# A change to a kernel

A Trainium2 kernel in Tile for eight cores. Each change is traced through the code before it is run; then its result is given, and at the end why.

## The inputs

From the reference program:

~~~python
D_MODEL = 1024
BATCH = 1
SEQ = 512
DEPTH = 1
N_META = 16
BLOCK_Q = 128
DIFF_HEADS = 8
DIFF_HEAD_DIM = 64
DIFF_V_DIM = 2 * DIFF_HEAD_DIM
DIFF_QK = DIFF_HEADS * 2 * DIFF_HEAD_DIM
DIFF_WIDTH = DIFF_HEADS * DIFF_V_DIM
SB_HEADS = 16
SB_HEAD_DIM = 64
SB_WIDTH = SB_HEADS * SB_HEAD_DIM
IN_SIZES = [DIFF_QK, DIFF_QK, DIFF_WIDTH, DIFF_WIDTH,
            SB_WIDTH, SB_WIDTH, SB_WIDTH, SB_WIDTH,
            D_MODEL, D_MODEL]
IN_OFFSETS = [int(v) for v in np.cumsum(IN_SIZES)[:-1]]
N_IN = int(sum(IN_SIZES))
DN_ALPHA = (2.0 * DEPTH) ** 0.25
DN_BETA = (8.0 * DEPTH) ** -0.25
LN_EPS = 1e-5
RMS_EPS = 1e-5
kernel_name = 'hybrid_diffattn_stickbreaking_gated_merge'
_drawn_inputs = setup_float32
def setup_float32(seed: int = 0) -> dict:
    key = jax.random.key(0)
    ks = jax.random.split(key, 14)
    f32 = jnp.float32
    x = jax.random.normal(ks[0], (BATCH, SEQ, D_MODEL), f32)
    meta_tokens = jax.random.normal(ks[1], (N_META, D_MODEL), f32)
    emb_ln_g = 1.0 + 0.02 * jax.random.normal(ks[2], (D_MODEL,), f32)
    emb_ln_b = 0.02 * jax.random.normal(ks[3], (D_MODEL,), f32)
    col_scale = np.concatenate([np.full((n,), DN_BETA if i in (2, 6) else 1.0, np.float32)
                                for i, n in enumerate(IN_SIZES)])
    w_in = jax.random.normal(ks[4], (DEPTH, D_MODEL, N_IN), f32) * (D_MODEL ** -0.5) * jnp.asarray(col_scale)
    b_gate = 0.01 * jax.random.normal(ks[5], (DEPTH, 2, D_MODEL), f32)
    diff_lambda = 0.1 * jax.random.normal(ks[6], (DEPTH, 4, DIFF_HEAD_DIM), f32)
    diff_subln_g = 1.0 + 0.02 * jax.random.normal(ks[7], (DEPTH, DIFF_V_DIM), f32)
    w_br_diff = jax.random.normal(ks[8], (DEPTH, DIFF_WIDTH, D_MODEL), f32) * (DIFF_WIDTH ** -0.5) * DN_BETA
    w_br_sb = jax.random.normal(ks[9], (DEPTH, SB_WIDTH, D_MODEL), f32) * (SB_WIDTH ** -0.5) * DN_BETA
    w_out = jax.random.normal(ks[10], (DEPTH, D_MODEL, D_MODEL), f32) * (D_MODEL ** -0.5) * DN_BETA
    ln_g = 1.0 + 0.02 * jax.random.normal(ks[11], (DEPTH, D_MODEL), f32)
    ln_b = 0.02 * jax.random.normal(ks[12], (DEPTH, D_MODEL), f32)
    return {'x': x, 'meta_tokens': meta_tokens, 'emb_ln_g': emb_ln_g, 'emb_ln_b': emb_ln_b,
            'w_in': w_in, 'b_gate': b_gate, 'diff_lambda': diff_lambda, 'diff_subln_g': diff_subln_g,
            'w_br_diff': w_br_diff, 'w_br_sb': w_br_sb, 'w_out': w_out, 'ln_g': ln_g, 'ln_b': ln_b}
def setup_float32(seed=0):
    import zlib
    import numpy as np
    out = dict(_drawn_inputs(seed))
    spreads = {}
    factors = {'meta_tokens': 4.293,
     'emb_ln_g': 2.765,
     'emb_ln_b': 2.734,
     'b_gate': 34.679,
     'diff_lambda': 5.519,
     'diff_subln_g': 34.807,
     'ln_g': 7.984,
     'ln_b': 8.168}
    for name, (base, spread) in spreads.items():
        noise = np.random.default_rng([zlib.crc32(name.encode()), seed]).standard_normal(out[name].shape)
        drawn = base * np.exp(spread * noise) if base else spread * noise
        out[name] = __import__('jax').numpy.asarray(drawn.astype(out[name].dtype))
    for name, factor in factors.items():
        out[name] = (out[name] * factor).astype(out[name].dtype)
    return out
def setup_inputs():
    return {k: jnp.asarray(v).astype(jnp.bfloat16) for k, v in setup_float32(0).items()}
~~~

## The kernel

This version passes the check below.

~~~python
import numpy as np
import ml_dtypes
from concourse import mybir, bass
from concourse.libnrt import PhysicalAddress
from concourse.replica_groups import get_dma_mask_from_physical, logical_to_physical_core_id
AF = mybir.ActivationFunctionType
ALU = mybir.AluOpType
bf = mybir.dt.bfloat16
f32 = mybir.dt.float32
f32r = mybir.dt.float32r
EPS = 1e-5
ALPHA = 2.0 ** 0.25
NEG = -1e30
GROUPS = [list(range(8))]
Q0 = [max(0, 128 * j - 16) for j in range(5)]
NC = [512 - q for q in Q0]
OFF = [0, 512, 912, 1184, 1328]
def input_shard_spec():
    return {}
def _consts():
    p = np.arange(128)
    ident = np.eye(128, dtype=np.float32)
    negtri = -(p[:, None] >= p[None, :]).astype(np.float32)
    c = np.arange(144)
    mask = np.where(p[:, None] < c[None, :], 0.0, NEG).astype(np.float32)
    grp = 0.125 * (p[:, None] // 8 == p[None, :] // 8).astype(np.float32)
    blob = np.concatenate([ident, negtri, mask, grp], axis=1).astype(ml_dtypes.bfloat16)
    same = (p[:, None] % 64 == p[None, :] % 64).astype(np.float32)
    sign = np.where(p < 64, 0.5, -0.5).astype(np.float32)
    fold = np.concatenate([0.5 * same, same * sign[:, None], ident], axis=1).astype(np.float32)
    slopes = 2.0 ** (-8.0 * np.arange(1, 9) / 8)
    alibi = (slopes[:, None] * np.arange(528)[None, :]).astype(np.float32)
    return blob, fold, alibi
def gather_route(node, to, frm):
    d = logical_to_physical_core_id(to, node, trn_type="TRN2")
    f = logical_to_physical_core_id(frm, node, trn_type="TRN2")
    return PhysicalAddress.from_phys(d), get_dma_mask_from_physical(f, d)
def kernel(tc, ins, outs):
    nc = tc.nc
    out = outs[0]
    x = ins["x"]
    pid = nc.partition_id()
    blob_h, fold_h, alibi_h = _consts()
    blob_d = nc.inline_tensor(blob_h, name="cblob")
    fold_d = nc.inline_tensor(fold_h, name="cfold")
    alibi_d = nc.inline_tensor(alibi_h, name="calibi")
    import contextlib
    es = contextlib.ExitStack()
    ET = mybir.EngineType
    with es:
        es.enter_context(nc.allow_non_contiguous_dma(reason="column blocks"))
        sb = es.enter_context(tc.sbuf_pool(name="sb", bufs=1))
        wk = es.enter_context(tc.sbuf_pool(name="wk", bufs=3))
        w2 = es.enter_context(tc.sbuf_pool(name="w2", bufs=2))
        sm = es.enter_context(tc.sbuf_pool(name="sm", bufs=8))
        pp = es.enter_context(tc.psum_pool(name="pp", bufs=8))
        def pt():
            return pp.tile([128, 512], f32, name="p")
        def ptb():
            return pp.tile([128, 1024], bf, name="p")
        xt = [sb.tile([128, 1024], bf, name=f"x{j}") for j in range(4)]
        x4 = sb.tile([128, 128], bf, name="x4")
        blob = sb.tile([128, 528], bf, name="blob")
        rows = sb.tile([16, 128], bf, name="rows")
        rows2 = sb.tile([3, 128], bf, name="rows2")
        nc.gpsimd.dma_start(out=xt[0][0:16, :], in_=ins["meta_tokens"][:, :])
        nc.sync.dma_start(out=xt[1][:, :], in_=x[0, 112:240, :])
        nc.scalar.dma_start(out=xt[0][16:128, :], in_=x[0, 0:112, :])
        nc.sync.dma_start(out=xt[2][:, :], in_=x[0, 240:368, :])
        nc.scalar.dma_start(out=xt[3][:, :], in_=x[0, 368:496, :])
        nc.sync.dma_start(out=x4[:], in_=x[0, 496:512, :].rearrange("r (k p) -> (r k) p", p=128))
        nc.gpsimd.dma_start(out=blob[:], in_=blob_d[:, :])
        nc.gpsimd.dma_start(out=rows[0:8, :], in_=ins["emb_ln_g"].rearrange("(k p) -> k p", p=128))
        nc.gpsimd.dma_start(out=rows[8:16, :], in_=ins["emb_ln_b"].rearrange("(k p) -> k p", p=128))
        ident = blob[:, 0:128]
        maskneg = blob[:, 256:400]
        wv_ = ins["w_in"][0].rearrange("(k p) (b c) -> p k b c", p=128, b=10)
        wblk = {}
        def load_w(b):
            t = sb.tile([128, 8, 128], bf, name=f"w{b}")
            nc.sync.dma_start(out=t[:], in_=wv_[:, :, b, bass.ds(pid * 128, 128)])
            wblk[b] = t
        load_w(4)
        load_w(5)
        load_w(0)
        load_w(1)
        wvt = sb.tile([128, 8, 2, 128], bf, name="wvt")
        nc.sync.dma_start(out=wvt[:, :, 1, :], in_=wv_[:, :, 6, bass.ds(pid * 128, 128)])
        nc.sync.dma_start(out=wvt[:, :, 0, :], in_=wv_[:, :, 2, bass.ds(pid * 128, 128)])
        nc.sync.dma_start(out=rows2[0:1, :], in_=ins["diff_subln_g"][:, :])
        nc.sync.dma_start(out=rows2[1:3, :], in_=ins["b_gate"][0, :, bass.ds(pid * 128, 128)])
        Bt = sb.tile([128, 528], f32, name="Bt")
        nc.sync.dma_start(out=Bt[:], in_=alibi_d[bass.ds(pid, 1), :].to_broadcast([128, 528]))
        lp = sb.tile([128, 4, 64], bf, name="lp")
        nc.sync.dma_start(out=lp[:], in_=ins["diff_lambda"][0:1].to_broadcast([128, 4, 64]))
        load_w(3)
        load_w(7)
        fold = sb.tile([128, 384], f32, name="fold")
        nc.sync.dma_start(out=fold[:], in_=fold_d[:, :])
        xr = sb.tile([128, 512], bf, name="xr")
        rowg = {}
        for nm in ("emb_ln_g", "emb_ln_b", "ln_g", "ln_b"):
            rowg[nm] = sb.tile([128, 512], bf, name="r" + nm)
        for h in range(2):
            hs = slice(64 * h, 64 * h + 64)
            cs = slice(512 * h, 512 * h + 512)
            nc.sync.dma_start(out=xr[hs, :], in_=x[0, bass.ds(pid * 64, 64), cs])
            for nm in rowg:
                v = ins[nm] if len(ins[nm].shape) == 1 else ins[nm][0]
                nc.sync.dma_start(out=rowg[nm][hs, :], in_=v[cs].partition_broadcast(64))
        load_w(8)
        load_w(9)
        wtail = {}
        for nm in ("w_br_sb", "w_br_diff", "w_out"):
            t = sb.tile([128, 8, 1024], bf, name="t" + nm)
            wtail[nm] = t
        def load_tail(nm):
            src = ins[nm][0].rearrange("(k p) c -> p k c", p=128)
            for hh in range(2):
                nc.sync.dma_start(out=wtail[nm][:, 4 * hh:4 * hh + 4, :], in_=src[:, 4 * hh:4 * hh + 4, :])
        load_tail("w_br_sb")
        load_tail("w_br_diff")
        load_tail("w_out")
        hT = sb.tile([128, 8, 528], bf, name="hT")
        mhalf = sb.tile([128, 1], f32, name="mhalf")
        m1 = sb.tile([128, 128], f32, name="m1")
        grp = sb.tile([128, 128], f32, name="grp")
        negtri = sb.tile([128, 128], f32r, name="negtri")
        negones = sb.tile([128, 128], f32r, name="negones")
        def rsqrt_pool(dst, src, n=128, neg=False):
            e = sm.tile([128, 1], f32, name="rsq")
            nc.gpsimd.tensor_scalar(e[:n], src, -1.0 if neg else 1.0, EPS, op0=ALU.mult, op1=ALU.add)
            nc.gpsimd.tensor_tensor(dst, e[:n], mhalf[:n], op=ALU.pow)
        warm = sb.tile([128, 512], bf, name="warm")
        nc.vector.memset(warm[:], 0.0)
        wact = sb.tile([128, 1], bf, name="wact")
        es.enter_context(tc.manual_schedule(engines={ET.DVE, ET.Activation, ET.Pool, ET.PE}))
        if True:
            nc.gpsimd.memset(mhalf[:], -0.5)
            nc.gpsimd.memset(m1[:], -1.0)
            nc.gpsimd.tensor_copy(negones[:], m1[:])
            nc.scalar.activation(wact[:], warm[:, 0:1], AF.Softplus)
            wp = pt()
            mean, rstd = {}, {}
            junk = sb.tile([128, 1024], bf, name="junk")
            def stats_dve(j, between=None):
                st = sm.tile([128, 2, 6], f32, name="st")
                nc.vector.bn_stats(st[:, 0, :], xt[j][:, 0:512])
                nc.vector.bn_stats(st[:, 1, :], xt[j][:, 512:1024])
                if between:
                    between()
                mv = sm.tile([128, 2], f32, name="mv")
                nc.vector.bn_aggr(mv[:], st[:].rearrange("p a b -> p (a b)"))
                mean[j] = mv[:, 0:1]
                rstd[j] = sm.tile([128, 1], f32, name="rs")
                rsqrt_pool(rstd[j][:], mv[:, 1:2])
            asum = {}
            def stats_act(j):
                asum[j] = sm.tile([128, 2], f32, name="as")
                nc.scalar.activation(junk[:], xt[j][:], AF.Identity, scale=1.0 / 1024, accum_out=asum[j][:, 0:1])
                nc.scalar.activation(junk[:], xt[j][:], AF.Square, scale=1.0 / 32, accum_out=asum[j][:, 1:2])
            def stats_fin(j):
                m2 = asum[j]
                nv = sm.tile([128, 1], f32, name="nv")
                nc.vector.scalar_tensor_tensor(nv[:], m2[:, 0:1], m2[:, 0:1], m2[:, 1:2], op0=ALU.mult, op1=ALU.subtract)
                mean[j] = m2[:, 0:1]
                rstd[j] = sm.tile([128, 1], f32, name="rs")
                rsqrt_pool(rstd[j][:], nv[:], neg=True)
            xh = {}
            def apply(j):
                xh[j] = sb.tile([128, 1024], bf, name=f"xh{j}")
                nc.vector.tensor_scalar(xh[j][:], xt[j][:], mean[j], rstd[j][:], op0=ALU.subtract, op1=ALU.mult)
            tp = {}
            BK = [(0, 0), (1, 0), (0, 1), (1, 1), (0, 2), (1, 2), (0, 3), (1, 3)]
            def warmup(n):
                for _ in range(n):
                    nc.tensor.matmul(wp[:], lhsT=warm[:, 0:128], rhs=warm[:], start=True, stop=True)
            def transp(j):
                g = j // 2
                if g not in tp:
                    tp[g] = (ptb(), ptb())
                for k in range(8):
                    b, o = BK[k]
                    o = 256 * o + 128 * (j % 2)
                    nc.tensor.transpose(tp[g][b][:, o:o + 128], xh[j][:, 128 * k:128 * k + 128], ident)
            def evac(g, k):
                b, o = BK[k]
                src = tp[g][b][:, 256 * o:256 * o + 256]
                dst = hT[:, k, 256 * g:256 * g + 256]
                if b == 1:
                    nc.scalar.activation(dst, src, AF.Identity, bias=cols[:, 8 + k:9 + k], scale=cols[:, k:k + 1])
                else:
                    nc.vector.tensor_scalar(dst, src, cols[:, k:k + 1], cols[:, 8 + k:9 + k], op0=ALU.mult, op1=ALU.add)
            warmup(14)
            stats_act(0)
            stats_dve(1)
            stats_act(3)
            stats_dve(2)
            apply(1)
            transp(1)
            warmup(3)
            stats_fin(0)
            nc.gpsimd.tensor_copy(grp[:], blob[:, 400:528])
            apply(2)
            transp(2)
            misc = ptb()
            rowp = misc[:, 0:16]
            nc.tensor.transpose(rowp, rows[:, :], ident[:16, :16])
            st4 = sm.tile([128, 6], f32, name="st4")
            mv4 = sm.tile([128, 2], f32, name="mv4")
            nc.vector.bn_stats(st4[:], x4[:])
            nc.vector.bn_aggr(mv4[:], st4[:])
            apply(0)
            transp(0)
            stats_fin(3)
            cols = sb.tile([128, 16], f32, name="cols")
            nc.vector.tensor_copy(cols[:], rowp)
            nc.vector.scalar_tensor_tensor(mv4[:, 1:2], mv4[:, 0:1], mv4[:, 0:1], mv4[:, 1:2], op0=ALU.mult, op1=ALU.add)
            ps4 = wp[:, 0:2]
            nc.tensor.matmul(ps4, lhsT=grp[:], rhs=mv4[:], start=True, stop=True)
            def projT(w, pieces, dst_ps, ks=range(8)):
                for (c0, c1, d) in pieces:
                    for k in ks:
                        nc.tensor.matmul(dst_ps[:, d:d + c1 - c0], lhsT=w[:, k, :], rhs=hT[:, k, c0:c1], start=(k == 0), stop=(k == 7))
            QF, KF, KC = (16, 528, 0), (0, 512, 0), (512, 528, 0)
            pq = pt()
            evac(0, 0)
            evac(0, 1)
            apply(3)
            for k in range(2, 8):
                evac(0, k)
            projT(wblk[4], [(16, 256, 0)], pq, range(4))
            transp(3)
            projT(wblk[4], [(16, 256, 0)], pq, range(4, 8))
            m4 = sm.tile([128, 2], f32, name="m4")
            nc.vector.tensor_copy(m4[:], ps4)
            nv4 = sm.tile([128, 1], f32, name="nv4")
            nc.vector.scalar_tensor_tensor(nv4[:], m4[:, 0:1], m4[:, 0:1], m4[:, 1:2], op0=ALU.mult, op1=ALU.subtract)
            rs4 = sm.tile([128, 1], f32, name="rs4")
            rsqrt_pool(rs4[:], nv4[:], neg=True)
            for k in range(6):
                evac(1, k)
            pk, pk2 = pt(), pt()
            projT(wblk[5], [(0, 256, 0)], pk)
            xh4 = sb.tile([128, 128], bf, name="xh4")
            nc.vector.tensor_scalar(xh4[:], x4[:], m4[:, 0:1], rs4[:], op0=ALU.subtract, op1=ALU.mult)
            for k in (6, 7):
                evac(1, k)
            tp4 = misc[:, 128:256]
            t4 = sb.tile([128, 16, 8], f32, name="t4")
            projT(wblk[4], [(256, 512, 240)], pq)
            nc.tensor.transpose(tp4, xh4[:], ident)
            nc.vector.tensor_tensor(t4[:], tp4.rearrange("p (r k) -> p r k", k=8), cols[:, 0:8].unsqueeze(1).to_broadcast([128, 16, 8]), op=ALU.mult)
            nc.vector.tensor_tensor(hT[:, :, 512:528].rearrange("p k r -> p r k"), t4[:], cols[:, 8:16].unsqueeze(1).to_broadcast([128, 16, 8]), op=ALU.add)
            projT(wblk[5], [(256, 512, 256)], pk)
            nc.gpsimd.tensor_copy(negtri[:], blob[:, 128:256])
            projT(wblk[4], [(512, 528, 496)], pq)
            projT(wblk[5], [KC], pk2)
        qd = sb.tile([128, 512], f32r, name="qd")
        kd = sb.tile([128, 528], f32r, name="kd")
        pqd = pt()
        projT(wblk[0], [QF], pqd)
        qs = sb.tile([128, 512], f32r, name="qs")
        ks = sb.tile([128, 640], f32r, name="ks")
        nc.gpsimd.tensor_scalar(ks[:, 528:640], m1[:, 0:112], 0.0, None, op0=ALU.mult)
        nc.vector.tensor_copy(ks[:, 0:512], pk[:])
        nc.scalar.activation(qs[:], pq[:], AF.Copy, scale=0.125)
        nc.vector.tensor_copy(ks[:, 512:528], pk2[:, 0:16])
        nc.gpsimd.affine_select(out=Bt[:, 384:528], in_=Bt[:, 384:528], pattern=[[-1, 144]],
                                compare_op=ALU.is_ge, fill=NEG, base=16, channel_multiplier=1)
        oa = [sb.tile([128, 8, 256], bf, name=f"oa{q}") for q in range(2)]
        for q in range(2):
            nc.gpsimd.memset(oa[q][:], 0.0)
        identr = sb.tile([128, 128], f32r, name="identr")
        nc.gpsimd.tensor_copy(identr[:], ident)
        nc.vector.tensor_scalar(qd[:], pqd[:], 0.125, None, op0=ALU.mult)
        zt = [[None, None] for _ in range(3)]
        def zcols(j, h, c0=0, c1=None):
            c1 = NC[j] if c1 is None else c1
            base = OFF[j] - OFF[2] if j >= 2 else 0
            return zt[min(j, 2)][h][:, base + c0:base + c1]
        spt = sb.tile([128, 2, 1344], f32r, name="spt")
        aT = sb.tile([128, 2, 1344], bf, name="aT")
        G = {3: spt[:, :, OFF[4]:OFF[4] + 16]}
        for j in (0, 1, 2):
            G[j] = sb.tile([128, 2, NC[j + 1]], f32r, name=f"G{j}")
        def sums(j):
            if j in (1, 2, 3):
                src = spt[:, :, OFF[j]:OFF[j] + NC[j]]
                nc.gpsimd.tensor_copy(G[j - 1][:, :, 0:128], src[:, :, 0:128])
                nc.vector.tensor_tensor(G[j - 1][:, :, 128:NC[j]], src[:, :, 128:NC[j]], G[j][:, :, :], op=ALU.add)
        SO, SN, JS = [0, 512, 912], [512, 400, 432], [(0,), (1,), (4, 3, 2)]
        for i in (2, 1, 0):
            zt[i] = [pt(), pt()]
            for j in JS[i]:
                for h in range(2):
                    hs = slice(64 * h, 64 * h + 64)
                    nc.tensor.matmul(zcols(j, h), lhsT=ks[hs, 128 * j:128 * j + 128], rhs=qs[hs, Q0[j]:512],
                                     start=(j in (0, 1, 4)), stop=False, skip_group_check=True)
            for j in JS[i]:
                for h in range(2):
                    m = maskneg[:, 16:144] if j == 0 else maskneg[:, 0:min(144, NC[j])]
                    nc.tensor.matmul(zcols(j, h, 0, m.shape[1]), lhsT=ident, rhs=m, start=False, stop=False, skip_group_check=True)
            for h in range(2):
                nc.scalar.activation(spt[:, h, SO[i]:SO[i] + SN[i]], zt[i][h][:, 0:SN[i]], AF.Softplus)
            for j in JS[i]:
                sums(j)
        pk = pt()
        projT(wblk[1], [KF], pk)
        nc.vector.tensor_copy(kd[:, 0:512], pk[:])
        pk2 = pt()
        projT(wblk[1], [KC], pk2)
        nc.vector.tensor_copy(kd[:, 512:528], pk2[:, 0:16])
        def prefix(i):
            for j in JS[i]:
                for h in range(2):
                    nc.tensor.matmul(zcols(j, h), lhsT=negtri[:], rhs=spt[:, h, OFF[j]:OFF[j] + NC[j]],
                                     start=False, stop=(j == 4), skip_group_check=True)
            for j in JS[i]:
                if j < 4:
                    for h in range(2):
                        nc.tensor.matmul(zcols(j, h, 128 if j else 112), lhsT=negones[:], rhs=G[j][:, h, :],
                                         start=False, stop=True, skip_group_check=True)
            for h in range(2):
                nc.scalar.activation(aT[:, h, SO[i]:SO[i] + SN[i]], zt[i][h][:, 0:SN[i]], AF.Exp)
        vt = sb.tile([128, 5, 256], bf, name="vt")
        vd, vs = vt[:, :, 0:128], vt[:, :, 128:256]
        def values(j, eng):
            p = pt()
            for k in range(8):
                nc.tensor.matmul(p[:, 0:256], lhsT=hT[:, k, 128 * j:128 * j + 128], rhs=wvt[:, k, :, :].rearrange("p a b -> p (a b)"),
                                 start=(k == 0), stop=(k == 7))
            if eng is nc.scalar:
                nc.scalar.copy(vt[:, j, :], p[:, 0:256])
            else:
                nc.vector.tensor_copy(vt[:, j, :], p[:, 0:256])
        def values_last():
            p = pt()
            for a_ in range(2):
                for k in range(8):
                    nc.tensor.matmul(p[:, 16 * a_:16 * a_ + 16], lhsT=wvt[:, k, a_, :], rhs=hT[:, k, 512:528], start=(k == 0), stop=(k == 7))
            v4 = sb.tile([128, 32], bf, name="v4")
            nc.vector.tensor_copy(v4[:], p[:, 0:32])
            return v4
        def values_last2(v4):
            p = ptb()
            for a_ in range(2):
                nc.tensor.transpose(p[:16, 128 * a_:128 * a_ + 128], v4[:, 16 * a_:16 * a_ + 16], ident)
            nc.tensor.transpose(p[:, 256:259], rows2[:, :], ident[:3, :3])
            nc.vector.tensor_copy(vt[:16, 4, :], p[:16, 0:256])
            nc.vector.tensor_scalar(sg4[:], p[:, 256:257], 0.4, None, op0=ALU.mult)
            nc.vector.tensor_scalar(hb[:], p[:, 257:259], 0.5, None, op0=ALU.mult)
        ex = {nm: sb.tile([128, 8, 64], bf, name="x" + nm) for nm in ("ys", "md", "ms", "yd")}
        cc = es.enter_context(tc.collective(replica_groups=GROUPS, shared_outs=[t[:] for t in ex.values()] + [t[:] for t in oa], sems=8))
        sem = dict(zip(list(ex) + [(0, 0), (0, 1), (1, 0), (1, 1)], cc.sems))
        inc = {}
        def send(nm, src):
            inc[nm] = cc.remote_dma_broadcast_einops(ex[nm][:], src[:].rearrange("p (s f) -> p s f", s=8), remote_sem=sem[nm], rearrange="R p S f -> S p R f")
        def recv(nm):
            cc.wait_inc(sem[nm], inc[nm], acquire=[ex[nm][:]])
        def fold_stats(src):
            st = sm.tile([128, 6], f32, name="fst")
            nc.vector.bn_stats(st[:], src)
            mv = sm.tile([128, 2], f32, name="fmv")
            nc.vector.bn_aggr(mv[:], st[:])
            return mv
        def fold_rows(mv):
            ps = pt()
            nc.tensor.matmul(ps[:, 0:2], lhsT=fold[:, 0:128], rhs=mv[:], start=True, stop=True)
            nc.tensor.matmul(ps[:, 2:3], lhsT=fold[:, 128:256], rhs=mv[:, 0:1], start=True, stop=True)
            md = sm.tile([128, 3], f32, name="fmd")
            nc.vector.tensor_copy(md[:], ps[:, 0:3])
            vv = sm.tile([128, 1], f32, name="fvv")
            nc.vector.scalar_tensor_tensor(vv[:], md[:, 2:3], md[:, 2:3], md[:, 1:2], op0=ALU.mult, op1=ALU.add)
            rs = sm.tile([128, 1], f32, name="frs")
            rsqrt_pool(rs[:], vv[:])
            return md, rs
        Sx, Ex, nmx, Px, ssx, dgx, ATx, yx, rrx = ({} for _ in range(9))
        def S_mm(i):
            L = 144 + 128 * i
            qsl = slice(128 * i, 128 * i + 128)
            lo = max(0, L - 512)
            S0 = [pt(), pt()] if lo else None
            S = [pt(), pt()]
            if lo:
                for c in range(2):
                    nc.tensor.matmul(S0[c][:, 0:16], lhsT=qd[64 * c:64 * c + 64, qsl], rhs=kd[64 * c:64 * c + 64, 0:lo], start=True, stop=True)
            for c in range(2):
                nc.tensor.matmul(S[c][:, 0:L - lo], lhsT=qd[64 * c:64 * c + 64, qsl], rhs=kd[64 * c:64 * c + 64, lo:L], start=True, stop=True)
            for c in range(2):
                E = w2.tile([128, 528], f32, name=f"E{c}")
                nm = sm.tile([128, 1], f32, name="nm")
                init = 3.0e38
                if lo:
                    nm0 = sm.tile([128, 1], f32, name="nm0")
                    nc.vector.tensor_tensor_reduce(out=E[:, 0:lo], in0=S0[c][:, 0:16], in1=Bt[:, 528 - L:528 - L + lo], scale=-1.0, scalar=init,
                                                   op0=ALU.add, op1=ALU.min, accum_out=nm0[:])
                    init = nm0[:]
                nc.vector.tensor_tensor_reduce(out=E[:, lo:L], in0=S[c][:, 0:L - lo], in1=Bt[:, 528 - L + lo:528], scale=-1.0, scalar=init,
                                               op0=ALU.add, op1=ALU.min, accum_out=nm[:])
                Px[i, c] = wk.tile([128, 528], bf, name=f"P{c}")
                ssx[i, c] = sm.tile([128, 1], f32, name="ss")
                nc.scalar.activation(Px[i, c][:, 0:L], E[:, 0:L], AF.Exp, bias=nm[:], scale=-1.0, accum_out=ssx[i, c][:])
        def dg(i):
            for c in range(2):
                r = sm.tile([128, 1], f32, name="r")
                nc.vector.reciprocal(r[:], ssx[i, c][:])
                dgx[i, c] = wk.tile([128, 128], bf, name=f"dg{c}")
                if c == 0:
                    nc.vector.tensor_scalar(dgx[i, c][:], ident, r[:], None, op0=ALU.mult)
                else:
                    nc.gpsimd.tensor_scalar(dgx[i, c][:], ident, r[:], nlam[:], op0=ALU.mult, op1=ALU.mult)
        def C(i):
            nt = i + 2
            ATx[i] = AT = w2.tile([128, 640], bf, name="AT")
            at = pt()
            yx[i] = y = pt()
            for j in range(nt):
                n = 128 if j < nt - 1 else 16
                o = at[:n, 128 * j:128 * j + 128] if j < nt - 1 else y[:n, 128:256]
                for c in range(2):
                    nc.tensor.matmul(o, lhsT=Px[i, c][:, 128 * j:128 * j + n], rhs=dgx[i, c][:], start=(c == 0), stop=(c == 1))
            w = 128 * (nt - 1)
            if i in (3, 1):
                nc.scalar.copy(AT[:, 0:w], at[:, 0:w])
                nc.vector.tensor_copy(AT[:16, w:w + 128], y[:16, 128:256])
            else:
                nc.vector.tensor_copy(AT[:, 0:w], at[:, 0:w])
                nc.scalar.copy(AT[:16, w:w + 128], y[:16, 128:256])
        def AV(i):
            nt = i + 2
            y = yx[i]
            for j in range(nt):
                n = 128 if j < nt - 1 else 16
                nc.tensor.matmul(y[:, 0:128], lhsT=ATx[i][:n, 128 * j:128 * j + 128], rhs=vd[:n, j, :], start=(j == 0), stop=(j == nt - 1))
            jk = w2.tile([128, 128], bf, name="jk")
            ssq = sm.tile([128, 1], f32, name="ssq")
            nc.scalar.activation(jk[:], y[:, 0:128], AF.Square, scale=128.0 ** -0.5, accum_out=ssq[:])
            rrx[i] = sm.tile([128, 1], f32, name="rr")
            rsqrt_pool(rrx[i][:], ssq[:])
        YdT = sb.tile([128, 512], bf, name="YdT")
        def yn_(i):
            rrx[i, "yn"] = yn = wk.tile([128, 128], bf, name="yn")
            nc.vector.tensor_scalar(yn[:], yx[i][:, 0:128], rrx[i][:], None, op0=ALU.mult)
        def T(i):
            qsl = slice(128 * i, 128 * i + 128)
            yn = rrx[i, "yn"]
            yt = ptb()
            nc.tensor.transpose(yt[:, 0:128], yn[:], ident)
            nc.vector.scalar_tensor_tensor(YdT[:, qsl], yt[:, 0:128], sg4[:], g2d[:, qsl], op0=ALU.mult, op1=ALU.mult)
        def tanh_of(b, bias=None):
            p = pt()
            projT(wblk[b], [QF], p)
            th = w2.tile([128, 512], f32, name="th")
            if bias is None:
                nc.scalar.activation(th[:], p[:], AF.Tanh, scale=0.5)
            else:
                nc.scalar.activation(th[:], p[:], AF.Tanh, bias=bias, scale=0.5)
            return p, th
        sgm = {}
        def m_gate(t_, b):
            return t_, tanh_of(b, bias=hb[:, t_:t_ + 1])[1]
        def m_send(g, nm):
            t_, th = g
            sgm[nm] = sb.tile([128, 512], bf, name=f"sg{t_}")
            nc.vector.tensor_scalar(sgm[nm][:], th[:], 0.5, 0.5, op0=ALU.mult, op1=ALU.add)
            send(nm, sgm[nm])
        lpp = sb.tile([128, 2, 64], f32, name="lpp")
        lps = sb.tile([128, 2], f32, name="lps")
        sg4 = sb.tile([128, 1], f32, name="sg4")
        hb = sb.tile([128, 2], f32, name="hb")
        lpe = sb.tile([128, 2], f32, name="lpe")
        nlam = sb.tile([128, 1], f32, name="nlam")
        hr = w2.tile([128, 512], f32, name="th")
        hrr = sb.tile([128, 512], f32r, name="hrr")
        mvr = fold_stats(xr[:])
        prefix(2)
        nc.vector.tensor_tensor(lpp[:, 0, :], lp[:, 0, :], lp[:, 1, :], op=ALU.mult)
        nc.vector.tensor_tensor(lpp[:, 1, :], lp[:, 2, :], lp[:, 3, :], op=ALU.mult)
        nc.vector.reduce_sum(lps[:], lpp[:], axis=mybir.AxisListType.X)
        prefix(1)
        prefix(0)
        md, rs = fold_rows(mvr)
        nc.scalar.activation(lpe[:], lps[:], AF.Exp)
        nc.vector.scalar_tensor_tensor(hr[:], xr[:], md[:, 0:1], rowg["emb_ln_g"][:], op0=ALU.subtract, op1=ALU.mult)
        nc.vector.scalar_tensor_tensor(hr[:], hr[:], rs[:], rowg["emb_ln_b"][:], op0=ALU.mult, op1=ALU.add)
        values(0, nc.scalar)
        v4 = values_last()
        S_mm(3)
        values(1, nc.scalar)
        nc.vector.tensor_scalar(hrr[:], hr[:], ALPHA, None, op0=ALU.mult)
        nc.vector.tensor_tensor(nlam[:], lpe[:, 1:2], lpe[:, 0:1], op=ALU.subtract)
        nc.vector.tensor_scalar(nlam[:], nlam[:], -0.2, None, op0=ALU.add)
        S_mm(2)
        values(2, nc.scalar)
        values_last2(v4)
        dg(3)
        values(3, nc.vector)
        dg(2)
        pgd, thd = tanh_of(3)
        C(3)
        C(2)
        S_mm(1)
        yp = pt()
        for j in range(5):
            n = 128 if j < 4 else 16
            for h in range(2):
                nc.tensor.matmul(yp[64 * h:64 * h + 64, Q0[j]:512], lhsT=vs[:n, j, 64 * h:64 * h + 64],
                                 rhs=aT[:n, h, OFF[j]:OFF[j] + NC[j]], start=(j == 0), stop=(j == 4), skip_group_check=True)
        AV(3)
        AV(2)
        S_mm(0)
        g2d = sb.tile([128, 512], bf, name="g2d")
        yn_(3)
        nc.vector.scalar_tensor_tensor(g2d[:], thd[:], 1.0, pgd[:], op0=ALU.add, op1=ALU.mult)
        yn_(2)
        pgs, ths = tanh_of(7)
        dg(1)
        dg(0)
        T(3)
        T(2)
        C(1)
        C(0)
        g2s = sb.tile([128, 512], bf, name="g2s")
        nc.vector.scalar_tensor_tensor(g2s[:], ths[:], 1.0, pgs[:], op0=ALU.add, op1=ALU.mult)
        YsT = sb.tile([128, 512], bf, name="YsT")
        nc.vector.scalar_tensor_tensor(YsT[:], yp[:], 0.5, g2s[:], op0=ALU.mult, op1=ALU.mult)
        send("ys", YsT)
        gmd = m_gate(0, 8)
        AV(1)
        AV(0)
        yn_(1)
        yn_(0)
        m_send(gmd, "md")
        gms = m_gate(1, 9)
        T(1)
        T(0)
        send("yd", YdT)
        epst = sb.tile([128, 1], f32, name="epst")
        nc.gpsimd.memset(epst[:], EPS)
        nc.scalar.activation(wact[:], epst[:], AF.Sqrt)
        m_send(gms, "ms")
        po = [pt(), pt()]
        for q in range(2):
            nc.tensor.matmul(po[q][:, 0:256], lhsT=identr[:], rhs=hrr[:, 256 * q:256 * q + 256], start=True, stop=False, skip_group_check=True)
        def branch(w, YA, half):
            p = pt()
            for cb in range(4):
                for R in range(8):
                    nc.tensor.matmul(p[:, 64 * cb:64 * cb + 64], lhsT=w[:, R, 512 * half + 128 * cb:512 * half + 128 * cb + 128], rhs=YA[:, R, :],
                                     start=(R == 0), stop=(R == 7))
            return p[:, 0:256]
        recv("ys")
        recv("md")
        recv("ms")
        ms = sb.tile([128, 2, 256], bf, name="ms")
        def branch_s(half):
            p = branch(wtail["w_br_sb"], ex["ys"], half)
            nc.vector.tensor_tensor(ms[:, half, :], p, ex["ms"][:, 4 * half:4 * half + 4, :].rearrange("p a b -> p (a b)"), op=ALU.mult)
        branch_s(0)
        branch_s(1)
        recv("yd")
        mg = sb.tile([128, 8, 64], bf, name="mg")
        mdm = sb.tile([128, 2, 256], bf, name="mdm")
        for half in range(2):
            p = branch(wtail["w_br_diff"], ex["yd"], half)
            nc.vector.tensor_tensor(mdm[:, half, :], p, ex["md"][:, 4 * half:4 * half + 4, :].rearrange("p a b -> p (a b)"), op=ALU.mult)
            nc.vector.tensor_tensor(mg[:, 4 * half:4 * half + 4, :].rearrange("p a b -> p (a b)"), mdm[:, half, :], ms[:, half, :], op=ALU.add)
        sto = sm.tile([128, 2, 6], f32, name="sto")
        for q, ks_ in ((0, (0, 1, 2, 3)), (1, (0, 1, 2, 3)), (0, (4, 5, 6, 7)), (1, (4, 5, 6, 7))):
            for k in ks_:
                for h in range(2):
                    nc.tensor.matmul(po[q][64 * h:64 * h + 64, 0:256], lhsT=mg[:, k, :],
                                     rhs=wtail["w_out"][:, k, 512 * h + 256 * q:512 * h + 256 * q + 256],
                                     start=False, stop=(k == 7), skip_group_check=True)
            if ks_[-1] == 7:
                nc.vector.bn_stats(sto[:, q, :], po[q][:, 0:256])
        mvo = sm.tile([128, 2], f32, name="fmv")
        nc.vector.bn_aggr(mvo[:], sto[:].rearrange("p a b -> p (a b)"))
        pso = pt()
        nc.tensor.matmul(pso[:, 0:2], lhsT=fold[:, 0:128], rhs=mvo[:], start=True, stop=True)
        nc.tensor.matmul(pso[:, 2:3], lhsT=fold[:, 128:256], rhs=mvo[:, 0:1], start=True, stop=True)
        mdo = sm.tile([128, 3], f32, name="fmd")
        nc.vector.tensor_copy(mdo[:], pso[:, 0:3])
        vvo = sm.tile([128, 1], f32, name="fvv")
        nc.vector.scalar_tensor_tensor(vvo[:], mdo[:, 2:3], mdo[:, 2:3], mdo[:, 1:2], op0=ALU.mult, op1=ALU.add)
        sdo = sm.tile([128, 1], f32, name="frs")
        nc.scalar.activation(sdo[:], vvo[:], AF.Sqrt, bias=epst[:])
        rso = sm.tile([128, 1], f32, name="rso")
        zg = w2.tile([128, 512], f32, name="th")
        for q in range(2):
            cs = slice(256 * q, 256 * q + 256)
            nc.vector.scalar_tensor_tensor(zg[:, cs], po[q][:, 0:256], mdo[:, 0:1], rowg["ln_g"][:, cs], op0=ALU.subtract, op1=ALU.mult)
        nc.vector.reciprocal(rso[:], sdo[:])
        ob = [sb.tile([128, 256], bf, name=f"ob{q}") for q in range(2)]
        for q in range(2):
            cs = slice(256 * q, 256 * q + 256)
            nc.vector.scalar_tensor_tensor(ob[q][:], zg[:, cs], rso[:], rowg["ln_b"][:, cs], op0=ALU.mult, op1=ALU.add)
        for arm in tc.SwitchCoreId([ET.Pool], n=512):
            r = arm.logical % 8
            dst, mask = gather_route(arm.node_id_4, arm.logical - r, arm.logical)
            n = sum(bin(gather_route(arm.node_id_4, arm.logical - r, arm.logical - r + q)[1]).count("1") for q in range(8))
            for q in range(2):
                for h in range(2):
                    hs = slice(64 * h, 64 * h + 64)
                    cc.remote_dma(oa[q][hs, r, :], ob[q][hs, :], remote_sem=sem[q, h], pid=dst.pnc, routing_id=dst.rid, dma_engine_mask=mask)
            if r == 0:
                for q in range(2):
                    for h in range(2):
                        cc.wait_inc(sem[q, h], n, acquire=[oa[q][64 * h:64 * h + 64]])
        ov = out[0].rearrange("(R r) (h q c) -> h q r R c", r=64, h=2, q=2)
        for q in range(2):
            for h in range(2):
                (nc.sync if h == 0 else nc.scalar).dma_start(out=ov[h, q], in_=oa[q][64 * h:64 * h + 64])
~~~

## The check

Each version is built for the chip and then run in the instruction-level simulator with its race detector on. The run must end, and the outputs must be finite and agree with the reference within bounds. A version can fail by a data race, a semaphore race, a deadlock, NaN or inf, wrong values, a read of memory that it has not written, or a refusal by the build. The simulator fills memory that was never written with NaN and refuses most reads of bytes that still belong to an earlier tile. Tile gives a tile its slot at its first write; tiles of one tag take their slots in the order in which the code first writes them, while other ready work may be reordered; a deadlock over slots is found when the kernel is built.

## Change 1, to the kernel above

~~~diff
--- before.py
+++ after.py
@@ -27,7 +27,7 @@
     blob = np.concatenate([ident, negtri, mask, grp], axis=1).astype(ml_dtypes.bfloat16)
     same = (p[:, None] % 64 == p[None, :] % 64).astype(np.float32)
     sign = np.where(p < 64, 0.5, -0.5).astype(np.float32)
-    fold = np.concatenate([0.5 * same, same * sign[:, None], ident], axis=1).astype(np.float32)
+    fold = np.concatenate([0.5 * same, same * sign[:, None]], axis=1).astype(np.float32)
     slopes = 2.0 ** (-8.0 * np.arange(1, 9) / 8)
     alibi = (slopes[:, None] * np.arange(528)[None, :]).astype(np.float32)
     return blob, fold, alibi
@@ -91,24 +91,25 @@
         nc.sync.dma_start(out=rows2[1:3, :], in_=ins["b_gate"][0, :, bass.ds(pid * 128, 128)])
         Bt = sb.tile([128, 528], f32, name="Bt")
         nc.sync.dma_start(out=Bt[:], in_=alibi_d[bass.ds(pid, 1), :].to_broadcast([128, 528]))
+        load_w(3)
+        xr = sb.tile([128, 512], bf, name="xr")
+        rowg = {}
+        def load_row(nm):
+            v = ins[nm] if len(ins[nm].shape) == 1 else ins[nm][0]
+            rowg[nm] = sb.tile([128, 512], bf, name="r" + nm)
+            nc.sync.dma_start(out=rowg[nm][:], in_=v.rearrange("(h c) -> h c", h=2).unsqueeze(1).to_broadcast([2, 64, 512]))
+        for h in range(2):
+            nc.sync.dma_start(out=xr[64 * h:64 * h + 64, :], in_=x[0, bass.ds(pid * 64, 64), 512 * h:512 * h + 512])
         lp = sb.tile([128, 4, 64], bf, name="lp")
         nc.sync.dma_start(out=lp[:], in_=ins["diff_lambda"][0:1].to_broadcast([128, 4, 64]))
-        load_w(3)
         load_w(7)
-        fold = sb.tile([128, 384], f32, name="fold")
+        fold = sb.tile([128, 256], f32, name="fold")
         nc.sync.dma_start(out=fold[:], in_=fold_d[:, :])
-        xr = sb.tile([128, 512], bf, name="xr")
-        rowg = {}
-        for nm in ("emb_ln_g", "emb_ln_b", "ln_g", "ln_b"):
-            rowg[nm] = sb.tile([128, 512], bf, name="r" + nm)
-        for h in range(2):
-            hs = slice(64 * h, 64 * h + 64)
-            cs = slice(512 * h, 512 * h + 512)
-            nc.sync.dma_start(out=xr[hs, :], in_=x[0, bass.ds(pid * 64, 64), cs])
-            for nm in rowg:
-                v = ins[nm] if len(ins[nm].shape) == 1 else ins[nm][0]
-                nc.sync.dma_start(out=rowg[nm][hs, :], in_=v[cs].partition_broadcast(64))
+        load_row("emb_ln_g")
+        load_row("emb_ln_b")
         load_w(8)
+        load_row("ln_g")
+        load_row("ln_b")
         load_w(9)
         wtail = {}
         for nm in ("w_br_sb", "w_br_diff", "w_out"):
@@ -191,75 +192,82 @@
                     nc.scalar.activation(dst, src, AF.Identity, bias=cols[:, 8 + k:9 + k], scale=cols[:, k:k + 1])
                 else:
                     nc.vector.tensor_scalar(dst, src, cols[:, k:k + 1], cols[:, 8 + k:9 + k], op0=ALU.mult, op1=ALU.add)
-            warmup(14)
-            stats_act(0)
-            stats_dve(1)
-            stats_act(3)
-            stats_dve(2)
-            apply(1)
-            transp(1)
-            warmup(3)
-            stats_fin(0)
-            nc.gpsimd.tensor_copy(grp[:], blob[:, 400:528])
-            apply(2)
-            transp(2)
-            misc = ptb()
-            rowp = misc[:, 0:16]
-            nc.tensor.transpose(rowp, rows[:, :], ident[:16, :16])
-            st4 = sm.tile([128, 6], f32, name="st4")
-            mv4 = sm.tile([128, 2], f32, name="mv4")
-            nc.vector.bn_stats(st4[:], x4[:])
-            nc.vector.bn_aggr(mv4[:], st4[:])
-            apply(0)
-            transp(0)
-            stats_fin(3)
-            cols = sb.tile([128, 16], f32, name="cols")
-            nc.vector.tensor_copy(cols[:], rowp)
-            nc.vector.scalar_tensor_tensor(mv4[:, 1:2], mv4[:, 0:1], mv4[:, 0:1], mv4[:, 1:2], op0=ALU.mult, op1=ALU.add)
-            ps4 = wp[:, 0:2]
-            nc.tensor.matmul(ps4, lhsT=grp[:], rhs=mv4[:], start=True, stop=True)
             def projT(w, pieces, dst_ps, ks=range(8)):
                 for (c0, c1, d) in pieces:
                     for k in ks:
                         nc.tensor.matmul(dst_ps[:, d:d + c1 - c0], lhsT=w[:, k, :], rhs=hT[:, k, c0:c1], start=(k == 0), stop=(k == 7))
             QF, KF, KC = (16, 528, 0), (0, 512, 0), (512, 528, 0)
-            pq = pt()
-            evac(0, 0)
-            evac(0, 1)
+            QA, KA = [(16, 256, 0)], [(0, 256, 0)]
+            cols = sb.tile([128, 16], f32, name="cols")
+            warmup(14)
+            stats_act(2)
+            stats_dve(1)
+            stats_dve(0)
+            apply(1)
+            st3 = sm.tile([128, 2, 6], f32, name="st")
+            nc.vector.bn_stats(st3[:, 0, :], xt[3][:, 0:512])
+            transp(1)
+            misc = ptb()
+            rowp = misc[:, 0:16]
+            nc.tensor.transpose(rowp, rows[:, :], ident[:16, :16])
+            apply(0)
+            warmup(2)
+            transp(0)
+            stats_fin(2)
+            nc.vector.bn_stats(st3[:, 1, :], xt[3][:, 512:1024])
+            mv3 = sm.tile([128, 2], f32, name="mv")
+            nc.vector.bn_aggr(mv3[:], st3[:].rearrange("p a b -> p (a b)"))
+            mean[3] = mv3[:, 0:1]
+            rstd[3] = sm.tile([128, 1], f32, name="rs")
+            rsqrt_pool(rstd[3][:], mv3[:, 1:2])
+            nc.gpsimd.tensor_copy(grp[:], blob[:, 400:528])
+            nc.vector.tensor_copy(cols[:], rowp)
+            pq, pk = pt(), pt()
+            for k in range(8):
+                evac(0, k)
+            projT(wblk[4], QA, pq)
+            apply(2)
             apply(3)
-            for k in range(2, 8):
-                evac(0, k)
-            projT(wblk[4], [(16, 256, 0)], pq, range(4))
+            projT(wblk[5], KA, pk, range(5))
+            transp(2)
             transp(3)
-            projT(wblk[4], [(16, 256, 0)], pq, range(4, 8))
+            projT(wblk[5], KA, pk, range(5, 8))
+            st4 = sm.tile([128, 6], f32, name="st4")
+            mv4 = sm.tile([128, 2], f32, name="mv4")
+            nc.vector.bn_stats(st4[:], x4[:])
+            nc.vector.bn_aggr(mv4[:], st4[:])
+            nc.vector.scalar_tensor_tensor(mv4[:, 1:2], mv4[:, 0:1], mv4[:, 0:1], mv4[:, 1:2], op0=ALU.mult, op1=ALU.add)
+            pqd = pt()
+            projT(wblk[0], QA, pqd)
+            pk2 = pt()
+            ps4 = pk2[:, 64:66]
+            nc.tensor.matmul(ps4, lhsT=grp[:], rhs=mv4[:], start=True, stop=True)
+            for k in range(6):
+                evac(1, k)
             m4 = sm.tile([128, 2], f32, name="m4")
             nc.vector.tensor_copy(m4[:], ps4)
             nv4 = sm.tile([128, 1], f32, name="nv4")
             nc.vector.scalar_tensor_tensor(nv4[:], m4[:, 0:1], m4[:, 0:1], m4[:, 1:2], op0=ALU.mult, op1=ALU.subtract)
             rs4 = sm.tile([128, 1], f32, name="rs4")
             rsqrt_pool(rs4[:], nv4[:], neg=True)
-            for k in range(6):
+            nc.gpsimd.tensor_copy(negtri[:], blob[:, 128:256])
+            for k in (6, 7):
                 evac(1, k)
-            pk, pk2 = pt(), pt()
-            projT(wblk[5], [(0, 256, 0)], pk)
+            projT(wblk[4], [(256, 512, 240)], pq)
             xh4 = sb.tile([128, 128], bf, name="xh4")
             nc.vector.tensor_scalar(xh4[:], x4[:], m4[:, 0:1], rs4[:], op0=ALU.subtract, op1=ALU.mult)
-            for k in (6, 7):
-                evac(1, k)
             tp4 = misc[:, 128:256]
             t4 = sb.tile([128, 16, 8], f32, name="t4")
-            projT(wblk[4], [(256, 512, 240)], pq)
+            projT(wblk[5], [(256, 512, 256)], pk, range(4))
             nc.tensor.transpose(tp4, xh4[:], ident)
+            projT(wblk[5], [(256, 512, 256)], pk, range(4, 8))
             nc.vector.tensor_tensor(t4[:], tp4.rearrange("p (r k) -> p r k", k=8), cols[:, 0:8].unsqueeze(1).to_broadcast([128, 16, 8]), op=ALU.mult)
             nc.vector.tensor_tensor(hT[:, :, 512:528].rearrange("p k r -> p r k"), t4[:], cols[:, 8:16].unsqueeze(1).to_broadcast([128, 16, 8]), op=ALU.add)
-            projT(wblk[5], [(256, 512, 256)], pk)
-            nc.gpsimd.tensor_copy(negtri[:], blob[:, 128:256])
+            projT(wblk[5], [KC], pk2)
             projT(wblk[4], [(512, 528, 496)], pq)
-            projT(wblk[5], [KC], pk2)
+            projT(wblk[0], [(256, 528, 240)], pqd)
         qd = sb.tile([128, 512], f32r, name="qd")
         kd = sb.tile([128, 528], f32r, name="kd")
-        pqd = pt()
-        projT(wblk[0], [QF], pqd)
         qs = sb.tile([128, 512], f32r, name="qs")
         ks = sb.tile([128, 640], f32r, name="ks")
         nc.gpsimd.tensor_scalar(ks[:, 528:640], m1[:, 0:112], 0.0, None, op0=ALU.mult)
@@ -406,7 +414,9 @@
                 r = sm.tile([128, 1], f32, name="r")
                 nc.vector.reciprocal(r[:], ssx[i, c][:])
                 dgx[i, c] = wk.tile([128, 128], bf, name=f"dg{c}")
-                if c == 0:
+                if c == 1 and i < 2:
+                    nc.vector.tensor_scalar(dgx[i, c][:], ident, r[:], nlam[:], op0=ALU.mult, op1=ALU.mult)
+                elif c == 0:
                     nc.vector.tensor_scalar(dgx[i, c][:], ident, r[:], None, op0=ALU.mult)
                 else:
                     nc.gpsimd.tensor_scalar(dgx[i, c][:], ident, r[:], nlam[:], op0=ALU.mult, op1=ALU.mult)
@@ -511,12 +521,12 @@
         AV(2)
         S_mm(0)
         g2d = sb.tile([128, 512], bf, name="g2d")
+        dg(1)
         yn_(3)
-        nc.vector.scalar_tensor_tensor(g2d[:], thd[:], 1.0, pgd[:], op0=ALU.add, op1=ALU.mult)
+        dg(0)
         yn_(2)
         pgs, ths = tanh_of(7)
-        dg(1)
-        dg(0)
+        nc.vector.scalar_tensor_tensor(g2d[:], thd[:], 1.0, pgd[:], op0=ALU.add, op1=ALU.mult)
         T(3)
         T(2)
         C(1)
~~~

### Trace

1. The hunks in order.
 - `_consts`: `fold` loses its third block, going from 384 to 256 columns of f32.
 - DMA section: `load_w(3)`, `xr` and `lp` change order. `rowg` tiles are filled by `load_row`, one DMA each from a [2, 64, 512] broadcast source. The `fold` tile becomes [128, 256].
 - Prologue: statistics move between engines (tile 2 on ACT; tiles 0, 1, 3 on DVE). The token order becomes 1, 0, then 2, 3. `ps4` moves from `wp` to `pk2[:, 64:66]`. `pqd` is projected in two pieces. Tags "st", "mv", "rs", "as", "nv" and PSUM tag "p" are touched.
 - `dg`: for `c == 1 and i < 2` the scaling moves from Pool to DVE.
 - Attention: `dg(1)`, `dg(0)` move before `yn_(3)`, `yn_(2)`, and `g2d` moves after `tanh_of(7)`.

2. Does any reader want the lost block of `fold`? The readers are `fold[:, 0:128]` and `fold[:, 128:256]`, in `fold_rows` and for `pso`. `identr` is copied from `ident`, which is in `blob`. The host array and the tile are both 256 wide. Closed.

3. `load_row`: `v` has 1024 elements, since `ln_g` is indexed `[0]`. `rearrange("(h c) -> h c", h=2)` gives [2, 512], `unsqueeze(1)` gives [2, 1, 512], and the broadcast gives [2, 64, 512]. In flat order, row h*64+i holds `v[512h:512h+512]`. The destination is `rowg[nm][:]`, [128, 512], so partitions 0..63 get half 0 and 64..127 half 1, as the old two DMAs gave. Both sides hold 65536 elements.
 The destination takes its partitions from dim 0 alone, step one row, and names each byte once. The step of 0 is on the source, and the Trainium skill's DMA page permits a repeating source. The slowest source dim is 2, so few engines carry it; that costs only time, and 128 runs of 1 KiB are far below the descriptor limit. Could differing ranks (3 against 2) be refused? The other DMAs here have equal shapes on both sides, so no line settles it; the element counts agree, and the Trainium skill does not say that ranks must agree. This remains a small open risk.

4. Names in the prologue. `evac` reads `cols` as a closure; `cols` is now created before `warmup(14)` and written by `nc.vector.tensor_copy(cols[:], rowp)` before the first `evac(0, k)`. `rowp` comes from the transpose of `rows`, earlier on PE.
 `mean`/`rstd`: 1 and 0 from `stats_dve`, 2 from `stats_act(2)` with `stats_fin(2)`, 3 from `mv3` and `rsqrt_pool(rstd[3][:], mv3[:, 1:2])`. Each `apply(j)` stands after its own. `st3` gets both halves before `bn_aggr`. Tags: "st" three tiles, "mv" three, "rs" four, each under 8. Closed.

5. In-order engines: does any pair wait on each other? DVE `apply(1)` waits for Pool's power, which waits for DVE's first `bn_aggr`, earlier. `evac(0, 0)` waits for `transp(0)`; that waits for `apply(0)`, earlier on DVE. On PE, `warmup(2)` waits for nothing new. Tile 2's `nv` waits for the two ACT passes at the head of ACT's queue. `projT(wblk[4], QA, pq)` waits for all eight evacuations, which precede `apply(2)`. `transp(2)` and `transp(3)` wait for `apply(2)` and `apply(3)`, and neither needs PE work after them. `ps4` waits for `mv4` and `grp`; DVE writes `mv4` before any `evac(1, k)`, and Pool copies `grp` after the fourth power. `m4` waits for `ps4`, which waits for no `evac(1, k)`. Every edge points back in the written order. Closed.

6. PSUM slots, in first-write order: `wp`, two of `tp[0]`, `misc`, `pq`, `pk`, two of `tp[1]` make 8. The ninth, `pqd`, needs a release. `wp` has no reader now, and its last access is `warmup(2)`, earlier on PE; `tp[0]` is also done after `evac(0, 7)`. The tenth, `pk2`, takes another of those. Then `pq`, `pk`, `pqd`, `pk2` are live with four slots free or coming free (`tp[0]`'s other, `tp[1]` two, `misc`). The six `zt` tiles use those and then the slots freed by `qs`, `ks` and `qd`, whose copies all precede `sums` on DVE or the softplus on ACT. The later `pk`, `pk2` bring the live total to 8. No cycle.

7. Accumulation bits. `pk` runs k = 0..4, then transposes into the two `tp[1]` banks, then k = 5..7. `start=(k == 0)` uses the true k, and no other group opens in `pk`'s bank. The second `pk` piece is split around a transpose into `misc`, another bank.
 `pq` pieces cover 0:240, 240:496, 496:512, each closed before the next starts. `pqd`: 0:240 from tokens 16..255, then `(256, 528, 240)`, 272 columns, ending at 512. A later start clears bits, not data, by the Trainium skill's PSUM page, so closed pieces keep their values.
 In `pk2`, `ps4` is one closed matmul at 64:66. `m4` copies it, and then KC starts at 0:16. PE's KC write is ordered after the DVE read through `xh4`, `tp4`, `t4` and the `hT` write. Closed.

8. Is `hT[:, :, 512:528]` written before its readers? `t4` and the following add write it. KC into `pk2`, the last piece of `pq` and the last of `pqd` all follow. The 256:512 pieces follow `evac(1, 6)` and `evac(1, 7)`. Closed.

9. `dg` on DVE: `tensor_scalar(dgx, ident, r, nlam)`. Both scalars are [128, 1] f32, the same dtype as the engine requires. All operands begin at partition 0. `nlam` is finished on DVE before `S_mm(2)`. Legal.

10. Slots around the moved `dg`. Tags `dg0`/`dg1` have three bufs; `dg(0)` is the fourth and waits for `C(3)`. On PE, `C(3)` precedes, needing `dg(3)` and `Px[3]`; its copies out are earlier on DVE and ACT. `dg(1)` and `dg(0)` need `ssx`, from ACT exps in `S_mm(1)` and `S_mm(0)`, both before `tanh_of(7)`. ACT waits for no later DVE work there. Tag "r" has eight tiles for eight bufs.

11. `g2d` later keeps `pgd` and `thd` longer. "th" has two bufs: `hr`, `thd`, then `ths`, which takes `hr`'s slot, freed at `hrr`. The next, in `m_gate(0, 8)`, waits for `g2d`, earlier on DVE. PSUM at `S_mm(0)`: `pgd`, `y3`, `y2`, `yp`, two of `S_mm(1)`, two new: 8 at most. `pgs` takes a slot after the `S_mm(1)` reductions, which precede on DVE. `g2d` does not depend on `pgs`, and `T(3)` reads `g2d` after it is written. No deadlock.

12. No semaphore or collective line changes; `send` and `recv` keep order. SBUF shrinks by 512 bytes a partition through `fold`.

13. Weighing: nothing certain to fail was found. The riskiest new access is `pk2[:, 64:66]` sharing a bank with KC, closed by `m4` reading first in a chain that KC depends on. The one thing not settled by the text is the rank-3 source against a rank-2 destination in `load_row`, which could only be a refusal by the build. The forecast is a pass.

Verdict before the run: it passes the check (chance of passing: 82 in 100).

### Result

The version passed the check.

## Why change 1 passed

A near version read memory that it had not written, or went out of bounds:

~~~text
concourse.bass_interp.WorkerFailure: Worker process crashed during simulation: 1 (exit code 1), 2 (exit code 1), 3 (exit code 1), 4 (exit code 1), 5 (exit code 1), 6 (exit code 1), 8 (exit code 1)
Worker 1 raised RuntimeError: Attempt to read data for sbuf tensor hT_180 (id: 34) accessed memory that's uninitialized
(The other workers' errors are in this exception's `raised`, and on stderr.)
~~~

From that version to this one:

~~~diff
--- before.py
+++ after.py
@@ -245,5 +245,4 @@
             for k in range(6):
                 evac(1, k)
-            projT(wblk[4], [(256, 512, 240)], pq)
             m4 = sm.tile([128, 2], f32, name="m4")
             nc.vector.tensor_copy(m4[:], ps4)
@@ -255,4 +254,5 @@
             for k in (6, 7):
                 evac(1, k)
+            projT(wblk[4], [(256, 512, 240)], pq)
             xh4 = sb.tile([128, 128], bf, name="xh4")
             nc.vector.tensor_scalar(xh4[:], x4[:], m4[:, 0:1], rs4[:], op0=ALU.subtract, op1=ALU.mult)
~~~

The easiest place to break is the order of `projT(wblk[4], [(256, 512, 240)], pq)` against `evac(1, k)`. That projection loops k from 0 to 7 and reads `hT[:, k, 256:512]`. Only `evac(1, k)` writes those columns, from `tp[1]`, one k at a time.

In the near version the projection stood after `for k in range(6)` and before `for k in (6, 7)`. Its matmuls for k = 6 and 7 therefore came in the code before the writes of `hT[:, 6, 256:512]` and `hT[:, 7, 256:512]`. Tile draws a dependency from a read to writes already traced, so nothing could make those two matmuls wait for writes that appear later. The bytes had never been written, and `hT` is a one-buffer tile filled once. The message agrees: an uninitialized read of `hT_180`. It does not print the columns; k = 6 is the likely first read.

In this version the projection follows `for k in (6, 7)`, so all eight blocks are written first. The later `projT(wblk[5], [(256, 512, 256)], pk, ...)` also follows them, and columns 512:528 are written by the `tensor_tensor` from `t4` before `projT(wblk[5], [KC], pk2)`. The deciding rule comes from the code and the message: the write must precede the read in the written order.

The trace in hindsight. The forecast was right. Step 8 decided it: "The 256:512 pieces follow `evac(1, 6)` and `evac(1, 7)`", which is exactly what the near version breaks.

Step 5 is false in "Tile 2's `nv` waits for the two ACT passes at the head of ACT's queue": the Softplus activation into `wact` stands ahead of them. The dependency named is still right.

The open doubt of step 3, a [2, 64, 512] source into a [128, 512] tile, is settled for the build and simulator by the pass; chip not run.

To carry over. When a projection over all k is moved among split evacuations of its input, check that every k block of the columns it reads is written earlier in the code, not just the first ones.
